# A change to a kernel

A Trainium2 kernel in raw Bass. Each change is traced through the code before it is run; then its result is given, and at the end why.

## The inputs

From the reference program:

~~~python
D_MODEL = 1024
BATCH = 1
SEQ = 1024
DEPTH = 4
DEC_BATCH = 8
DEC_SEQ = 1
PAST_LEN = 1024
PAGE_SIZE = 128
N_MIXERS = 3
N_RET = (DEPTH + 2) // 3
N_DIFF = (DEPTH + 1) // 3
N_LRU = DEPTH // 3
RET_HEADS = 4
RET_DK = 256
RET_DV = 512
RET_QK = RET_HEADS * RET_DK
RET_V = RET_HEADS * RET_DV
RET_CHUNK = 128
DIFF_HEADS = 8
DIFF_DK = 64
DIFF_DV = 2 * DIFF_DK
DIFF_QK = DIFF_HEADS * 2 * DIFF_DK
DIFF_V = DIFF_HEADS * DIFF_DV
Q_BLOCK = 128
LRU_WIDTH = 1536
LRU_BLOCKS = 12
LRU_BW = LRU_WIDTH // LRU_BLOCKS
CONV_W = 4
LRU_C = 8.0
NORM_EPS = 1e-6
kernel_name = 'hybrid_ret_diffattn_rglru_step'
~~~

The reference program's inputs, by name, type and shape:

~~~text
x_prompt: float32 [1, 1024, 1024]
x_sample: float32 [8, 1, 1024]
state_ret: float32 [2, 8, 4, 256, 512]
cache_k: float32 [1, 80, 128, 8, 128]
cache_v: float32 [1, 80, 128, 8, 128]
page_table: int32 [8, 8]
state_lru_h: float32 [1, 8, 1536]
state_lru_conv: float32 [1, 8, 3, 1536]
norm_g: float32 [4, 1024]
ret_w_in: float32 [2, 1024, 6144]
ret_w_out: float32 [2, 2048, 1024]
diff_w_in: float32 [1, 1024, 4096]
diff_q_gain: float32 [1, 64]
diff_k_gain: float32 [1, 64]
diff_lam_q1: float32 [1, 64]
diff_lam_k1: float32 [1, 64]
diff_lam_q2: float32 [1, 64]
diff_lam_k2: float32 [1, 64]
diff_sub_gain: float32 [1, 128]
diff_w_out: float32 [1, 1024, 1024]
lru_w_in: float32 [1, 1024, 3072]
lru_conv_w: float32 [1, 4, 1536]
lru_conv_b: float32 [1, 1536]
lru_wa: float32 [1, 12, 128, 128]
lru_ba: float32 [1, 1536]
lru_wx: float32 [1, 12, 128, 128]
lru_bx: float32 [1, 1536]
lru_lambda: float32 [1, 1536]
lru_w_out: float32 [1, 1536, 1024]
~~~

## The kernel

This version passes the check below. Parts that the changes do not touch are left out, as marked.

~~~python
from contextlib import ExitStack
import math
import numpy as np
import concourse.bass as bass
from concourse import mybir
P = 128
D_MODEL = 1024
SEQ = 1024
NS = 8
T = SEQ + NS
KT = D_MODEL // P
CHUNKS = [(0, 384), (384, 384), (768, 264)]
# ... lines 13 to 17 left out
RH, RDK, RDV = 4, 256, 512
# ... lines 19 to 21 left out
RET_UNITS = RH * RU_IN + RU_OUT
DH, DV = 8, 128
PAGES = 8
LAM_INIT = 0.8 - 0.6 * math.exp(-0.3 * 1)
DIFF_IN, DIFF_OUT = 32, 8
LRU_W, LRU_B = 1536, 12
LRU_IN, LRU_OUT = 24, 16
# ... lines 29 to 33 left out
AX = mybir.AxisListType
# ... lines 35 to 56 left out
        self.eng, self.sem, self.n, self.off = eng, sem, 0, 0
# ... lines 58 to 62 left out
        self.at, self.per = self.n, per
        self.off = (i - start) * per
    def done(self, rounds):
        assert self.n - self.at == self.per, (self.n - self.at, self.per)
        self.n = self.at + self.per * rounds
        self.off = 0
class Pos:
    def __init__(self, base, i=0, per=0):
        self.base, self.i, self.per = base, i, per
    def at(self, k):
        return self.base + k if self.per == 0 else self.i * self.per + (self.base + k)
    def half(self, k):
        return (self.base + k) // 2 if self.per == 0 else self.i * (self.per // 2) + (self.base + k) // 2
class Arena:
    def __init__(self, ap, size):
        self.ap, self.size, self.at = ap, size, 0
    def take(self, *shape):
        n = int(np.prod(shape))
        assert self.at + n <= self.size, f"arena: {self.at + n} of {self.size}"
        v = self.ap[:, self.at:self.at + n]
        self.at += n
        names = "abcd"[:len(shape)]
        if len(shape) > 1:
            kw = {names[i]: shape[i] for i in range(1, len(shape))}
            v = v.rearrange(f"p ({' '.join(names)}) -> p {' '.join(names)}", **kw)
        return v
UNIT_AT = [0, RET_UNITS, RET_UNITS + DIFF_IN + DIFF_OUT, RET_UNITS + DIFF_IN + DIFF_OUT + LRU_IN + LRU_OUT]
# ... lines 90 to 94 left out
def trunk(nc, A, LAYERS=4):
    ctx = ExitStack()
    with ctx:
        def sb(name, shape, dt=F32):
            return ctx.enter_context(nc.sbuf_tensor(name, shape, dt))
        def sem(name):
            return ctx.enter_context(nc.semaphore(name))
# ... lines 102 to 107 left out
        ident, ones = sb("ident", [P, P]), sb("ones", [P, P])
# ... lines 109 to 141 left out
        def hold(eng, x):
            eng.sem_inc(held[x], 1)
# ... lines 144 to 149 left out
        def split_hi(act, unit, raw, j, kt=KT):
# ... lines 151 to 153 left out
        def split_lo(pool, unit, j, kt=KT):
            pool.wait_ge(w_hi, unit.at(j) + 1)
            pool.tensor_tensor(Wl[:, j % 2, 0:kt * P], wraw[:, j % 2, 0:kt * P],
                               Wh[:, j % 2, 0:kt * P].bitcast(F32), ALU.subtract).then_inc(w_lo, 1)
            pool.wait_ge(w_lo, unit.at(j) + 1)
            pool.sem_inc(raw_free, 1)
        def unit_bank(j, c):
            return bank[(j + c) % 2]
        def unit_chunk(pe, unit, j, c, f, kt=KT, ks=None, new_h=False):
# ... lines 163 to 201 left out
        def norm_pe(pe, layer, c):
# ... lines 203 to 207 left out
            nc.tensor.matmul(NB[:, 0:w], ones[:, :], ss[:, c0:c0 + w], start=True, stop=True).then_inc(nrm_ps, 1)
# ... lines 209 to 261 left out
        def residual_dve(dve, unit, j, m, c, final, sqb, sqn):
# ... lines 263 to 266 left out
            nc.vector.tensor_tensor(x, unit_bank(j, c)[:, 0:w], x, ALU.add).then_inc(unit_ev, 1)
# ... lines 268 to 277 left out
        al = arena()
# ... lines 279 to 285 left out
        def input_sp(sp):
            sp.sem_inc(raw_free, CR)
# ... lines 288 to 338 left out
        def input_dve(dve, ch):
            nc.vector.memset(ones[:, :], 1.0).then_inc(const_ms, 1)
# ... lines 341 to 401 left out
        al = arena()
# ... lines 403 to 449 left out
        CREDITS = [(x, 1) for x in (r_tr, r_te, r_sc, r_sd, r_qd, r_o, r_st, r_su, r_sq, r_rs, r_on,
# ... lines 451 to 454 left out
        def done(n):
            return n + 2
        def ret_sp(sp, lay):
# ... lines 458 to 464 left out
            def value_rows(h, bs):
                n8, ntr = Pos(8 * RH * j_, h, 8), Pos(RTR * RH * j_, h, RTR)
                if 0 in bs:
# ... lines 468 to 470 left out
                    sp.wait_ge(r_vst, Pos(RH * j_, h, 1).at(0) * 16 + 16)
                for b in bs:
                    if b >= 4:
                        sp.wait_ge(r_sn, done(n8.at(b - 4)))
                    sp.dma_start(vbr[:, b % 4, :], v_d[b:b + 1, :].to_broadcast([P, RDV])).then_inc(r_vld[b % 4], 16)
# ... lines 476 to 629 left out
        def ret_pe(pe, lay):
            f = FILL_AT[lay]
            with pe.Fori(0, RH) as h:
                unit, raw, n1, n8, ntr = ret_places(lay, h)
                for s in range(36):
# ... lines 635 to 691 left out
                    if t == 10:
                        pe.wait_ge(r_fs, done(n1.at(0)))
                        for d in range(4):
                            last = nc.tensor.matmul(SC[:, 160:160 + NS], ones[:, :], sq_s[:, d, :], start=(d == 0),
                                                    stop=(d == 3))
                        last.then_inc(r_fin, 1)
        def ret_act(act, lay):
            j_ = lay // 3
            with act.Fori(0, RH) as h:
                unit, raw, n1, n8, ntr = ret_places(lay, h)
                n2, n4, n6 = (Pos(x * RH * j_, h, x) for x in (2, 4, 6))
                for s in range(36):
# ... lines 704 to 726 left out
                    for b in (range(4) if s == 12 else [t] if 4 <= t < NS else []):
                        act.wait_ge(r_sst[b % 4], n2.at(b // 4) * 16 + 16)
# ... lines 729 to 732 left out
                    if 0 <= t - 2 < NBLK:
                        r = t - 2
                        act.wait_ge(r_tr, done(ntr.at(18 + r)))
                        act.wait_ge(r_on_st[r % 2], n4.at(r // 2) * 16 + 16)
# ... lines 737 to 746 left out
                    if 0 <= t - 1 < NS:
                        b = t - 1
                        act.wait_ge(r_hc, n1.at(0) * 16 + 16)
                        act.wait_ge(r_sld[b % 4], n2.at(b // 4) * 16 + 16)
# ... lines 751 to 770 left out
        def ret_dve(dve, ch, lay):
            with dve.Fori(0, RH) as h:
                unit, raw, n1, n8, ntr = ret_places(lay, h)
                n2 = Pos(2 * RH * (lay // 3), h, 2)
                ch.loop(h, 0, RCH)
                for s in range(36):
# ... lines 777 to 793 left out
                    if 0 <= t - 1 < NBLK:
# ... lines 795 to 800 left out
                        else:
                            dve.wait_ge(r_su, prior(n8.at(r)))
                            nc.vector.scalar_tensor_tensor(St[:, 0, :], St[:, 0, :], gamC, SB0[:, :], ALU.mult, ALU.add)
                            nc.vector.scalar_tensor_tensor(St[:, 1, :], St[:, 1, :], gamC, SB1[:, :], ALU.mult,
                                                           ALU.add).then_inc(r_su, 1)
# ... lines 806 to 808 left out
                    if 0 <= t < NBLK:
# ... lines 810 to 813 left out
                        nc.vector.tensor_tensor(qdT[:, t % 2, :, :], qT[:, :, t * P:(t + 1) * P],
                                                qdec.rearrange("p (x n) -> p x n", x=1).to_broadcast([P, 2, P]),
                                                ALU.mult).then_inc(r_qd, 1)
                    if 0 <= t - 1 < NS:
                        b = t - 1
                        dve.wait_ge(r_vld[b % 4], n2.at(b // 4) * 16 + 16)
                        dve.wait_ge(r_sg, done(n8.at(b)))
                        for x in range(2):
                            last = nc.vector.scalar_tensor_tensor(sring[:, b % 4, x, :], vbr[:, b % 4, :],
                                                                  kT[:, x, SEQ + b:SEQ + b + 1], sring[:, b % 4, x, :],
                                                                  ALU.mult, ALU.add)
# ... lines 825 to 830 left out
                    if t == 11:
                        dve.wait_ge(r_fin, done(n1.at(0)))
                        rsqrt(dve, ch, SC[:, 160:160 + NS], 1.0 / RDV, rs_s[:, :], nt)
                        nc.vector.tensor_tensor(so[:, :, :], so[:, :, :],
                                                rs_s[:, :].rearrange("p (x n) -> p x n", x=1).to_broadcast([P, 4, NS]),
                                                ALU.mult).then_inc(r_fo, 1)
            ch.done(RH)
        def ret_pool(pool, lay):
            with pool.Fori(0, RH) as h:
                unit = Pos(UNIT_AT[lay], h, RU_IN)
                for j in range(RU_IN):
                    split_lo(pool, unit, j + 1)
        PG = PAGES * P
        TX = SEQ + P
        al = arena()
# ... lines 846 to 851 left out
        kring, vring = al.take(2, PG), al.take(2, PG)
        prod = al.take(TX)
        dgst = al.take(2, WMAX)
# ... lines 855 to 860 stand in the diff
        lamv = sc2[:, 0, 0, 0:256].rearrange("p (a d) -> p a d", a=4)
        lam2, negl = al.take(2), al.take(1)
        ptab = al.take(NS * PAGES)
        ppk = al.take(3 * NS)
        assert A["cache_k"].shape[1] <= 128 and PAGES <= 9
        rsk, rsn, ktmp = al.take(18), al.take(18), al.take(2, 18)
        stok, sbt = al.take(2, PAGES, NS), al.take(PAGES)
        pTs = al.take(9 * NS)
# ... lines 869 to 876 left out
        DTR, DOB = bank[4], bank[5]
# ... lines 878 to 880 left out
        d_tr, d_te = sem("d_tr"), sem("d_te")
        d_kn = sem("d_kn")
        d_qs = sem("d_qs")
        d_t3, d_ns, d_nr, d_nn, d_ng = (sem(x) for x in ("d_t3", "d_ns", "d_nr", "d_nn", "d_ng"))
        d_qst, d_qb = sem("d_qst"), sem("d_qb")
# ... lines 886 to 891 stand in the diff
        d_o, d_sq, d_rs, d_on = sem("d_o"), sem("d_sq"), sem("d_rs"), sem("d_on")
        d_th = sem("d_th")
        d_gst, d_ost = sems("d_gst", 2), sems("d_ost", 2)
# ... lines 895 to 901 stand in the diff
        SLABS = {5: [0], 6: [1, 2], 7: [3, 4], 8: [5], 9: [6, 7]}
# ... lines 903 to 909 stand in the diff
            for s in range(12):
                if attn:
                    out += [("V", x) for x in V_AT.get(s, [])]
                if attn and 1 <= s <= 8:
                    out += [("B", s - 1, x) for x in range((s - 1) // 4 + 1)]
                if proj:
# ... lines 916 to 922 stand in the diff
        class Round:
            def __init__(self, i, proj, attn, dyn):
                uses = diff_uses(proj, attn)
                self.i, self.proj, self.attn = i, proj, attn
                def pos(base, per):
                    return Pos(base, i, per) if dyn else Pos(base + per * i)
                self.unit = pos(UNIT_AT[1], 4)
                self.n1, self.n2, self.n3, self.n4, self.n8 = (pos(0, x) for x in (1, 2, 3, 4, 8))
                self.p1, self.p4, self.p8, self.p16 = (pos(-x, x) for x in (1, 4, 8, 16))
                self.base = Pos(DN0 - DN, i, DN) if dyn else Pos(0 if i == 0 else DN0 + (i - 1) * DN)
                self.tr = lambda *use: self.base.at(uses.index(use))
        def diff_rounds(eng, body, ch=None):
            body(Round(0, True, False, False))
            with eng.Fori(1, DH) as i:
                if ch is not None:
                    ch.loop(i, 1, DCH_PER)
                body(Round(i, True, True, True))
            if ch is not None:
                ch.done(DH - 1)
            body(Round(DH, False, True, False))
        def diff_sp(sp):
            win, wout = A["diff_w_in"][0], A["diff_w_out"][0]
            def weights(h, j):
                load_w(sp, Pos(RAW_AT[1], h, 4), j, w_block(win, 0, KT, h * P + COLS[j] * D_MODEL))
            def slab(cache, ring, ld, used, n8, h, b):
                sp.wait_ge(used, n8.at(b) + 1)
                hold(sp, "sp")
                for p in range(PAGES):
# ... lines 951 to 957 left out
            def query_rows(r):
                sp.wait_ge(d_qs, done(r.n2.at(0)))
                sp.dma_start(q_d, qtk[0:NS, SEQ:TX]).then_inc(d_qst, 16)
                sp.wait_ge(d_qst, r.n1.at(0) * 16 + 16)
                sp.dma_start(qb[:, :, :].rearrange("p b d -> p (b d)"),
# ... lines 963 to 969 stand in the diff
                        slab(A["cache_k"], kring, d_kld, d_ku, r.n8, i, x)
                    if what == "Q" and r.proj:
                        query_rows(r)
                    if what == "W" and r.proj:
                        weights(i, x)
                    if what == "N" and r.proj and not last_proj:
                        weights(i + 1, x)
                    if what == "N" and last_proj:
                        load_w(sp, Pos(RAW_AT[1] + 32), x, w_block(wout, 0, KT, x * P))
# ... lines 979 to 986 left out
            sp.dma_start(gqb, A["diff_q_gain"].to_broadcast([P, 64])).then_inc(d_ld, 16)
            sp.dma_start(gkb, A["diff_k_gain"].to_broadcast([P, 64])).then_inc(d_ld, 16)
            for x, name in enumerate(("diff_lam_q1", "diff_lam_k1", "diff_lam_q2", "diff_lam_k2")):
                sp.dma_start(lamv[:, x, :], A[name].to_broadcast([P, 64])).then_inc(d_ld, 16)
# ... lines 991 to 993 left out
            body(Round(0, True, False, False))
            with sp.Fori(1, DH - 1) as i:
                body(Round(i, True, True, True))
            body(Round(DH - 1, True, True, False), True)
            body(Round(DH, False, True, False))
            out_sp(sp, 1, wout, UNIT_AT[1] + 32, RAW_AT[1] + 32, [(4, 0)], diff_stage_wait, loaded=2,
                   after=lru_setup_sp if LAYERS > 2 else None)
        def diff_stage_wait(sp, lay):
            for x in range(2):
                sp.wait_ge(d_gst[x], 16 * DH * (2 - x) + 16)
                sp.wait_ge(d_ost[x], 16 * 4 * DH + 16)
            for x in (d_kst, d_vst, d_sst):
                sp.wait_ge(x, 16 * DH + 16)
            sp.wait_ge(d_rows, 32 * DH + 16)
            sp.wait_ge(d_sfo, done(DH - 1))
            sp.wait_ge(d_te, done(DN0 + (DH - 1) * DN + len(diff_uses(False, True)) - 1))
        def diff_pe(pe):
            def body(r):
                def bank_free(*use):
                    pe.wait_ge(d_te, prior(r.tr(*use)))
                def scores(t):
                    pe.wait_ge(d_mx, prior(r.p16.at(2 * t)))
                    W = (t + 1) * P
                    for a in range(0, W, 512):
                        e = min(W, a + 512)
                        for m in range(2):
                            last = nc.tensor.matmul(SSC[m][:, a:e], qf[64 * m:64 * m + 64, t * P:(t + 1) * P],
                                                    kf[64 * m:64 * m + 64, a:e], start=True, stop=True)
                            if e == W:
                                last.then_inc(d_sc, 1)
                def probs(tb, half):
                    bank_free("B", tb, half)
                    for y in range(min(4, tb + 1 - 4 * half)):
                        b = 4 * half + y
                        last = nc.tensor.transpose(DTR[:, y * P:(y + 1) * P], sc2[:, tb % 2, 0, b * P:(b + 1) * P],
                                                   ident[:, :])
                    last.then_inc(d_tr, 1)
                for s in range(12):
                    if r.attn and s < NBLK:
                        if s == 0:
# ... lines 1034 to 1046 stand in the diff
                        pe.wait_ge(d_pc, done(r.p8.at(s - 1)))
                        probs(s - 1, 0)
                    if r.attn and NBLK // 2 < s <= NBLK:
                        probs(s - 1, 1)
                    if r.proj:
                        unit_chunk(pe, r.unit, s // NC_, s % NC_, FILL_AT[1], ks=range(KT // 2, KT))
                        for x in T1_AT.get(s, []):
# ... lines 1054 to 1057 left out
                            for b, w in blocks_of(cs):
                                o = b * P - c0
                                last = nc.tensor.transpose(DTR[0:w, o:o + P], hraw[:, x % 2, o:o + w], ident[:, :])
                            last.then_inc(d_tr, 1)
                        if s in T2_AT:
                            x = T2_AT[s]
                            pe.wait_ge(d_kn, done(r.n2.at(x)))
                            if r.attn:
# ... lines 1066 to 1070 left out
                    if r.attn and 1 <= s <= NBLK:
                        tb = s - 1
                        pe.wait_ge(d_te, done(r.tr("B", tb, tb // 4)))
                        pe.wait_ge(d_on, prior(r.p8.at(tb)))
                        for b in range(tb + 1):
                            last = nc.tensor.matmul(DOB[:, 0:P], pT[:, tb % 2, b, :], vf[:, b, :], start=(b == 0),
                                                    stop=(b == tb))
                        last.then_inc(d_o, 1)
                    if r.attn and 2 <= s <= 9:
# ... lines 1080 to 1086 stand in the diff
                    if r.proj and s == 9:
                        pe.wait_ge(d_t2e, done(r.n2.at(1)))
                        pe.wait_ge(d_sb, done(r.n1.at(0)))
                        hold(pe, "pe")
                        for m in range(2):
                            for p in range(PAGES):
# ... lines 1093 to 1095 left out
                if r.proj:
# ... lines 1097 to 1099 left out
                    for p in range(PAGES):
                        nc.tensor.transpose(DTR[:, p * NS:(p + 1) * NS], es[0:NS, 0, p * P:(p + 1) * P],
                                            ident[0:NS, 0:NS])
                    nc.tensor.matmul(DTR[:, 64:72], ones[0:NS, :], diagw[0:NS, :], start=True, stop=True)\
                      .then_inc(d_tr, 1)
            diff_rounds(pe, body)
            out_pe(pe, 1, UNIT_AT[1] + 32, [(4, 0)], LAST == 1)
        def diff_act(act):
# ... lines 1108 to 1111 left out
            def t1_copy(r, x):
# ... lines 1113 to 1116 left out
                act.wait_ge(d_tr, done(r.tr("T1", x)))
                if x == K0:
                    act.wait_ge(d_kst, r.n1.at(0) * 16 + 16)
                    act.wait_ge(d_rows, r.n2.at(0) * 16 + 16)
                if x == V0:
                    act.wait_ge(d_vst, r.n1.at(0) * 16 + 16)
                if cs == 2:
                    rows = {0: qtk[0:NS, SEQ:TX], 1: ktk[0:NS, SEQ:TX], 3: vs8[0:NS, :]}[js]
                    act.activation(rows, DTR[0:NS, 256:384], ACT.Copy)
                if x == 11:
                    act.activation(vsf, hraw[:, 1, 256:264], ACT.Copy)
                act.activation(dst[:, c0:c0 + nb * P], DTR[:, 0:nb * P], ACT.Copy).then_inc(d_te, 1)
                if x in (2, 5):
                    act.wait_ge(d_te, done(r.tr("T1", x)))
                    act.sem_inc(d_t3, 1)
            def body(r):
# ... lines 1133 to 1138 left out
                for s in range(12):
                    j, c = divmod(s, NC_)
                    c0, w = CHUNKS[c]
                    for x in V_AT.get(s, []) if r.attn else []:
                        act.wait_ge(d_tr, done(r.tr("V", x)))
# ... lines 1144 to 1150 stand in the diff
                            act.wait_ge(d_tr, done(r.tr("B", tb, half)))
                            nb = min(4, tb + 1 - 4 * half)
                            act.activation(pT[:, tb % 2, 4 * half:4 * half + nb, :].rearrange("p b t -> p (b t)"),
                                           DTR[:, 0:nb * P], ACT.Copy).then_inc(d_te, 1)
                    if r.attn and 2 <= s <= 9:
                        act.wait_ge(d_rs, done(r.p8.at(s - 2)))
                        if s > 2:
                            act.wait_ge(d_tr, done(r.tr("D", s - 3)))
                        act.activation(donb, DOB[:, 0:P], ACT.Copy, scale=drs).then_inc(d_on, 1)
                    if r.attn and s < NBLK:
                        W = (s + 1) * P
                        act.wait_ge(d_nm, done(r.p8.at(s)))
                        for m in range(2):
                            act.activation(sc2[:, s % 2, m, 0:W], sc2[:, s % 2, m, 0:W], ACT.Exp,
                                           bias=nm2[:, s % 2, m:m + 1], accum_out=l2[:, s % 2, m:m + 1]).then_inc(d_ex, 1)
                    if r.proj:
# ... lines 1167 to 1170 left out
                        if j != 2:
                            if s == 9:
                                act.wait_ge(unit_ev, ev_val(r.unit.at(2), 2))
                            if s < 2:
                                act.wait_ge(d_tr, r.base.at(0) + 1)
                            else:
                                act.wait_ge(d_tr, done(r.tr("T1", {9: 5, 10: 5}.get(s, s - 2))))
                            act.activation(hraw[:, s % 2, 0:w], src, ACT.Copy).then_inc(unit_ev, 1)
                        else:
                            act.wait_ge(d_gst[c % 2], (r.n1.at(0) if c == 1 else r.n2.at(c // 2)) * 16 + 16)
                            act.activation(dgst[:, c % 2, 0:w], src, ACT.Tanh, scale=0.5).then_inc(d_th, 1)
                        for x in T1_AT.get(s, []):
# ... lines 1183 to 1186 left out
                        if s in T2_AT:
                            x = T2_AT[s]
                            act.wait_ge(d_t2, done(r.n2.at(x)))
                            act.activation((qf, kf)[x], SSC[x], ACT.Copy).then_inc(d_t2e, 1)
                        if s == 9:
                            act.wait_ge(d_kn, done(r.n2.at(1)))
# ... lines 1193 to 1197 left out
                    if r.attn and 1 <= s <= NBLK:
                        act.wait_ge(d_o, done(r.p8.at(s - 1)))
                        act.activation(junk, DOB[:, 0:P], ACT.Square, accum_out=dsq).then_inc(d_sq, 1)
                    if r.attn and 2 <= s <= 9:
                        tb = s - 2
                        act.wait_ge(d_tr, done(r.tr("D", tb)))
                        act.wait_ge(d_ost[tb % 2], r.p4.at(tb // 2) * 16 + 16)
                        act.activation(donst[:, tb % 2, :], DTR[:, 0:P], ACT.Copy, scale=sgf).then_inc(d_te, 1)
                        act.wait_ge(d_te, done(r.tr("D", tb)))
                        act.dma_start(on_d[bass.ds(i - 1, 1), :, tb * P:(tb + 1) * P].rearrange("a p t -> (a p) t"),
                                      donst[:, tb % 2, :]).then_inc(d_ost[tb % 2], 16)
                    if r.proj and s == 10:
                        act.wait_ge(d_snm, done(r.n1.at(0)))
                        for m in range(2):
                            act.activation(es[0:NS, m, :], SSC[m][0:NS, :], ACT.Exp, bias=snm[0:NS, m:m + 1],
                                           accum_out=sl[0:NS, m:m + 1])
                        for m in range(2):
# ... lines 1215 to 1221 stand in the diff
                if r.proj:
                    t1_copy(r, 11)
                    act.wait_ge(d_te, done(r.tr("T1", 11)))
# ... lines 1225 to 1228 left out
            diff_rounds(act, body)
            out_act(act, 1, UNIT_AT[1] + 32, RAW_AT[1] + 32, [(4, 0)], LAST == 1)
        DCH_PER = 183
        def diff_dve(dve, ch):
# ... lines 1233 to 1235 left out
            ch.link(nc.vector.tensor_copy(pk, ids[:, :, 0:PAGES:3]))
            for y in (1, 2):
                n = (PAGES - y + 2) // 3
                last = nc.vector.scalar_tensor_tensor(pk[:, :, 0:n], ids[:, :, y:PAGES:3], float(128 ** y), pk[:, :, 0:n],
                                                      ALU.mult, ALU.add)
# ... lines 1241 to 1246 left out
            nc.vector.tensor_reduce(lam2, prod[:, 0:P].rearrange("p (a d) -> p a d", a=2), AX.X, ALU.add)\
# ... lines 1248 to 1253 left out
            ch.link(nc.vector.scalar_tensor_tensor(negl, lam2[:, 1:2], -LAM_INIT, lam2[:, 0:1], ALU.add, ALU.subtract))
            dve.sem_inc(d_set, 1)
            def max_scores(r, t, m):
                W = (t + 1) * P
                dve.wait_ge(d_sc, done(r.p16.at(2 * t + m)))
                if m == 0 and t >= 2:
                    dve.wait_ge(d_tr, done(r.tr("B", t - 2, (t - 2) // 4)))
                hold(dve, "dve")
                nc.vector.tensor_tensor_reduce(
                    out=sc2[:, t % 2, m, 0:W], in0=SSC[m][:, 0:W], in1=strip[:, SEQ - W:SEQ], scale=1.0,
                    scalar=-1e30, op0=ALU.add, op1=ALU.max, accum_out=mx2[:, t % 2, m:m + 1]).then_inc(d_mx, 1)
            def combine(r, tb):
                W = (tb + 1) * P
# ... lines 1267 to 1271 left out
                nc.vector.scalar_tensor_tensor(sc2[:, tb % 2, 0, 0:W], sc2[:, tb % 2, 1, 0:W], ratio,
                                               sc2[:, tb % 2, 0, 0:W], ALU.mult, ALU.add).then_inc(d_pc, 1)
            def norm(r, x):
                dve.wait_ge(d_ns, done(r.n2.at(x)))
                nc.vector.tensor_reduce(rsk[:, 0:16], nsq[0].rearrange("p (g d) -> p g d", d=64), AX.X, ALU.add)
                nc.vector.tensor_reduce(rsk[:, 16:18], nsq[1].rearrange("p (g d) -> p g d", d=64), AX.X, ALU.add)\
                  .then_inc(d_nr, 1)
                dve.wait_ge(d_nr, done(r.n2.at(x)))
                dve.wait_ge(d_kn, prior(r.n2.at(x)))
                rsqrt(dve, ch, rsk, 1.0 / 64, rsn, ktmp, d_nn)
            def body(r):
                if r.attn:
                    ch.link(nc.vector.tensor_scalar(strip, strip, 0.5, None, ALU.mult))
                if r.proj:
                    ch.link(nc.vector.tensor_scalar(sbt, sbt, 0.5, None, ALU.mult))
                for s in range(12):
                    if r.attn and s < NBLK:
                        max_scores(r, s, 0)
                    if r.attn and 1 <= s <= EARLY:
                        combine(r, s - 1)
                    if r.attn and 2 <= s <= 9:
                        tb = s - 2
                        dve.wait_ge(d_sq, done(r.p8.at(tb)))
                        d0 = rl0[:, tb % 2:tb % 2 + 1]
                        ch.link(nc.vector.scalar_tensor_tensor(dx, dsq, d0, d0, ALU.mult, ALU.mult))
                        dve.wait_ge(d_on, prior(r.p8.at(tb)))
                        rsqrt(dve, ch, dx, 1.0 / DV, drs, rnt)
                        nc.vector.tensor_tensor(drs, drs, d0, ALU.mult).then_inc(d_rs, 1)
                    if r.attn and s < NBLK:
                        max_scores(r, s, 1)
# ... lines 1302 to 1308 stand in the diff
                        nc.vector.tensor_tensor(osq2, osm, osm, ALU.mult).then_inc(d_ssq, 1)
                    if r.proj:
                        if 6 <= s <= 8:
                            c = s - 6
                            w = CHUNKS[c][1]
                            dve.wait_ge(d_th, done(r.n3.at(c)))
                            dve.wait_ge(unit_ev, ev_val(r.unit.at(2), c) - 1)
                            nc.vector.scalar_tensor_tensor(dgst[:, c % 2, 0:w], dgst[:, c % 2, 0:w], 1.0,
                                                           unit_bank(2, c)[:, 0:w], ALU.add, ALU.mult)\
# ... lines 1318 to 1323 stand in the diff
                            ch.link(nc.vector.tensor_tensor(prod[0:NS, 0:P], qtk[0:NS, SEQ:TX], ktk[0:NS, SEQ:TX],
                                                            ALU.mult))
                            ch.link(nc.vector.tensor_reduce(sself[0:NS, :],
                                                            prod[0:NS, 0:P].rearrange("p (g d) -> p g d", d=64),
                                                            AX.X, ALU.add))
                        for b in SLABS.get(s, []):
                            if b == 0:
                                dve.wait_ge(d_qb, r.n1.at(0) * 16 + 16)
                            dve.wait_ge(d_kld[b % 2], (r.n4.at(b // 2) * PAGES) * 16 + 16 * PAGES)
                            ch.link(nc.vector.tensor_tensor(
                                prod[:, 0:PG].rearrange("p (g d) -> p g d", g=PAGES),
                                kring[:, b % 2, :].rearrange("p (g d) -> p g d", g=PAGES),
                                qb[:, b, :].rearrange("p (a d) -> p a d", a=1)
                                .to_broadcast([P, PAGES, P]), ALU.mult))
                            nc.vector.tensor_reduce(stok[:, :, :, b].rearrange("p m g -> p g m"),
                                                    prod[:, 0:PG].rearrange("p (g m d) -> p g m d", g=PAGES, m=2),
                                                    AX.X, ALU.add).then_inc(d_ku, 1)
                            dve.wait_ge(d_ku, r.n8.at(b) + 3)
                        if s in NORM_AT:
                            norm(r, NORM_AT.index(s))
                        if s == 9:
                            for m in range(2):
                                last = nc.vector.tensor_tensor(stok[:, m, :, :], stok[:, m, :, :],
                                                               sbt.rearrange("p (g a) -> p g a", a=1)
                                                               .to_broadcast([P, PAGES, NS]), ALU.add)
                            last.then_inc(d_sb, 1)
                    if r.proj and s == 10:
                        dve.wait_ge(d_st, done(r.n1.at(0)))
                        nc.vector.tensor_reduce(smx[0:NS, 0:1], SSC[0][0:NS, :], AX.X, ALU.max)
                        ch.link(nc.vector.tensor_reduce(smx[0:NS, 1:2], SSC[1][0:NS, :], AX.X, ALU.max))
# ... lines 1354 to 1356 left out
                        ch.link(nc.vector.tensor_tensor(sl[0:NS, :], sl[0:NS, :], sef[0:NS, :], ALU.add))
# ... lines 1358 to 1360 left out
                        ch.link(nc.vector.tensor_scalar(wself[0:NS, :], sef[0:NS, 1:2], sl[0:NS, 1:2], None, ALU.mult))
                        ch.link(nc.vector.scalar_tensor_tensor(wself[0:NS, :], sef[0:NS, 0:1], sl[0:NS, 0:1],
                                                               wself[0:NS, :], ALU.mult, ALU.add))
# ... lines 1364 to 1370 stand in the diff
                        rsqrt(dve, ch, fsum, 1.0 / DV, ors, ont)
                        nc.vector.scalar_tensor_tensor(osm, osm, sgf, ors, ALU.mult, ALU.mult).then_inc(d_sfo, 1)
                if r.proj:
                    dve.wait_ge(d_tr, done(r.tr("P")))
                    nc.vector.tensor_copy(pTs, DTR[:, 0:72]).then_inc(d_te, 1)
                    dve.wait_ge(d_te, done(r.tr("P")))
# ... lines 1377 to 1387 stand in the diff
                        pool.wait_ge(d_nr, prior(n2.at(j)))
                        pool.tensor_tensor(nsq[1], v[:, SEQ:TX], v[:, SEQ:TX], ALU.mult)
                        pool.tensor_tensor(nsq[0], v[:, 0:SEQ], v[:, 0:SEQ], ALU.mult).then_inc(d_ns, 1)
                        pool.wait_ge(d_nn, done(n2.at(j)))
                        for x, (ga_, ge) in enumerate(((16, 18), (0, 16))):
                            part = g3[:, ga_:ge, :]
                            pool.tensor_tensor(part, part, rsn[:, ga_:ge].rearrange("p (g a) -> p g a", a=1)
                                               .to_broadcast([P, ge - ga_, 64]), ALU.mult).then_inc(d_ng, 1)
# ... lines 1396 to 1401 stand in the diff
        OH, OC, OHS, OCS = 0, 1, 4, 12
        al = arena()
        xpad = al.take(3 + SEQ)
        xcv, gtr, gti, ga, gm, hb, lg, pb = (al.take(T) for _ in range(8))
        al.at = LRU_STAGE + 2 * KT * WMAX
# ... lines 1407 to 1423 left out
        CREDITS += [(x, 1) for x in (l_xc, l_tg, l_at, l_m, l_sq, l_h, l_th, l_pr)] + [(l_gt, 12)]
        CREDITS += [(x, 16) for x in (l_hst,)]
        LU, LF = UNIT_AT[2], FILL_AT[2]
        def lru_at(n):
            return (Pos(LU, n, 2), Pos(0, n, 1), Pos(0, n, 2), Pos(0, n, 3), Pos(0, n, 6))
# ... lines 1429 to 1435 left out
        def lru_setup_sp(sp):
            rows = 0
            for name in ("state_lru_conv", "state_lru_h", "lru_conv_w", "lru_conv_b", "lru_ba", "lru_bx", "lru_lambda"):
                src = {"state_lru_conv": lambda a: a[0].rearrange("b r w -> (b r) w"),
                       "state_lru_h": lambda a: a[0], "lru_conv_w": lambda a: a[0]}.get(name, lambda a: a)(A[name])
# ... lines 1441 to 1444 left out
        def lru_sp(sp):
            win, wout = A["lru_w_in"][0], A["lru_w_out"][0]
            def weights(n):
                for j in range(2):
                    load_w(sp, Pos(LU, n, 2), j, w_block(win, 0, KT, n * P + j * LRU_W))
# ... lines 1450 to 1457 left out
            with sp.Fori(0, LRU_B // 2 - 1) as i:
# ... lines 1459 to 1468 left out
        def lru_pe(pe):
# ... lines 1470 to 1474 left out
            def block(n, slot, pair):
                unit, n1, n2, n3, n6 = lru_at(n)
# ... lines 1477 to 1488 left out
            with pe.Fori(0, LRU_B // 2) as i:
# ... lines 1490 to 1498 left out
        def lru_act(act):
            act.wait_ge(l_z, 1)
            act.activation(sp_[1], sp_[1], ACT.Exp).then_inc(l_z, 1)
            def block(n):
                unit, n1, n2, n3, n6 = lru_at(n)
# ... lines 1504 to 1534 left out
            with act.Fori(0, LRU_B) as n:
# ... lines 1536 to 1551 left out
        def lru_dve(dve, ch):
# ... lines 1553 to 1560 left out
            ch.link(nc.vector.tensor_scalar(s, z, 2.0, None, ALU.add))
# ... lines 1562 to 1565 left out
            for k in range(17, 2, -2):
                ch.link(nc.vector.scalar_tensor_tensor(p, p, 1.0 / k, q, ALU.add, ALU.mult))
            ch.link(nc.vector.scalar_tensor_tensor(p, p, 1.0, s, ALU.add, ALU.mult))
            ch.link(nc.vector.tensor_scalar(neg, neg, 0.0, 0.5, ALU.max, ALU.mult))
            ch.link(nc.vector.tensor_tensor(p, p, neg, ALU.add))
# ... lines 1571 to 1573 left out
            dve.sem_inc(l_set, 1)
            def block(n):
                unit, n1, n2, n3, n6 = lru_at(n)
# ... lines 1577 to 1584 left out
                for k in range(4):
                    tap = lp[:, LW + k:LW + k + 1]
                    src_s = cs[:, :, k] if k < 3 else xs8
                    if k == 0:
                        nc.vector.tensor_scalar(xcv[:, SEQ:T], src_s, tap, lp[:, LB:LB + 1], ALU.mult, ALU.add)
                        ins = nc.vector.tensor_scalar(xcv[:, 0:SEQ], xpad[:, 0:SEQ], tap, lp[:, LB:LB + 1], ALU.mult,
                                                      ALU.add)
                    else:
                        nc.vector.scalar_tensor_tensor(xcv[:, SEQ:T], src_s, tap, xcv[:, SEQ:T], ALU.mult, ALU.add)
                        ins = nc.vector.scalar_tensor_tensor(xcv[:, 0:SEQ], xpad[:, k:k + SEQ], tap, xcv[:, 0:SEQ],
                                                             ALU.mult, ALU.add)
# ... lines 1596 to 1598 left out
                def g_mul(c):
# ... lines 1600 to 1602 left out
                    nc.vector.scalar_tensor_tensor(lg[:, c0:c0 + w], lg[:, c0:c0 + w], 1.0,
                                                   unit_bank(1, c)[:, 0:w], ALU.add, ALU.mult).then_inc(unit_ev, 1)
# ... lines 1605 to 1608 left out
                nc.vector.scalar_tensor_tensor(gm, gm, 1.0, gtr, ALU.add, ALU.mult).then_inc(l_m, 1)
# ... lines 1610 to 1626 left out
            dve.sem_inc(l_oev, 1)
# ... lines 1628 to 1642 left out
        def _(sp):
            for x, n in CREDITS:
                sp.sem_inc(x, n)
            sp.sem_inc(unit_ps, CR_PS)
            sp.sem_inc(unit_ev, CR)
# ... lines 1648 to 1723 left out
~~~

## The check

Each version is built for the chip and then run in the instruction-level simulator with its race detector on. The run must end, and the outputs must be finite and agree with the reference within bounds. A version can fail by a data race, a semaphore race, a deadlock, NaN or inf, wrong values, a read of memory that it has not written, or a refusal by the build. The simulator fills memory that was never written with NaN and refuses most reads of bytes that still belong to an earlier tile. The race detector takes semaphore waits and drains, with what follows from them, as order. Queue order serves between TensorE's matmuls and transposes, except in the row-tile case below; on another engine it does not order a compute instruction's write after an earlier compute instruction's read, whatever the distance. It also counts as data races, when nothing orders them, two engines on one PSUM bank and 32-partition quadrant, reads included; two matmuls from different row tiles of one tiling mode into one bank and quadrant; and two Pool instructions in which different Q7 cores both read or both write the same 16 partitions, the cores being counted from each operand's start partition. A wait on an engine's compute instruction covers its earlier compute instructions. Most reads of SBUF or PSUM bytes last written under another tensor's name are refused, padding included.

## Change 1, to the kernel above

~~~diff
--- before.py
+++ after.py
@@ -855,6 +855,7 @@
         donst = al.take(2, P)
         donb, junk = al.take(P), al.take(P)
         vs8 = al.take(P)
+        vsum = al.take(2, P)
         qb = al.take(NS, P)
         gqb, gkb = al.take(64), al.take(64)
         sgf = al.take(1)
@@ -886,6 +887,7 @@
         d_t2, d_t2e = sem("d_t2"), sem("d_t2e")
         d_kld, d_vld = sems("d_kld", 2), sems("d_vld", 2)
         d_ku, d_vu = sem("d_ku"), sem("d_vu")
+        d_vw = sem("d_vw")
         d_sb, d_st, d_snm, d_sex, d_spc = sem("d_sb"), sem("d_st"), sem("d_snm"), sem("d_sex"), sem("d_spc")
         d_ssq, d_sfo = sem("d_ssq"), sem("d_sfo")
         d_sc, d_mx, d_nm, d_ex, d_pc = sem("d_sc"), sem("d_mx"), sem("d_nm"), sem("d_ex"), sem("d_pc")
@@ -895,7 +897,7 @@
         d_kst, d_vst, d_sst, d_rows = sem("d_kst"), sem("d_vst"), sem("d_sst"), sem("d_rows")
         CREDITS += [(x, 1) for x in (d_qs, d_t3, d_ns, d_nr, d_nn, d_ng, d_tr, d_te, d_kn, d_t2, d_t2e, d_sb, d_st, d_snm, d_sex, d_spc, d_ssq, d_sfo,
                                      d_sc, d_mx, d_nm, d_ex, d_pc, d_o, d_sq, d_rs, d_on, d_th)]
-        CREDITS += [(x, 2) for x in (d_ku, d_vu)]
+        CREDITS += [(x, 2) for x in (d_ku, d_vu)] + [(d_vw, 1)]
         CREDITS += [(x, 16) for x in (*d_gst, *d_ost, d_kst, d_vst, d_sst, d_rows)]
         Q0, K0, G0, V0 = 0, 3, 6, 9
         COLS = (0, 1, 3, 2)
@@ -903,7 +905,9 @@
         T1_AT = {1: [0], 2: [1], 3: [2], 4: [3], 5: [4], 6: [5], 10: [9], 11: [10, 11]}
         EARLY = 5
         NORM_AT = (4, 7)
-        V_AT = {0: [0], 1: [1], 2: [2], 3: [3], 4: [4], 5: [5], 6: [6], 7: [7]}
+        V_AT = {3: [0, 1], 5: [2, 3], 7: [4, 5], 9: [6, 7]}
+        VSUM_AT = {2: [0, 1], 4: [2, 3], 6: [4, 5], 8: [6, 7]}
+        VW_AT = ((0, 1, 2, 3), (4, 5), (6, 7))
         T2_AT = {8: 0, 9: 1}
         def diff_uses(proj, attn):
             out = []
@@ -916,7 +920,7 @@
                     out += [("T1", x) for x in T1_AT.get(s, [])]
                 if attn and 2 <= s <= 9:
                     out.append(("D", s - 2))
-                if attn and s == 9:
+                if attn and s == 10:
                     out.append(("F",))
             return out + [("P",)] * proj
         DN0, DN = len(diff_uses(True, False)), len(diff_uses(True, True))
@@ -963,7 +967,7 @@
                              q_d.rearrange("(a b) d -> a (b d)", a=1).to_broadcast([P, NS * P])).then_inc(d_qb, 16)
             def body(r, last_proj=False):
                 i = r.i
-                for what, x in (("V", 0), ("V", 1), ("K", 0), ("K", 1), ("W", 2), ("V", 2), ("W", 3), ("V", 3), ("V", 4), ("V", 5), ("V", 6), ("N", 0), ("V", 7), ("Q", 0), ("K", 2), ("K", 3), ("K", 4), ("K", 5), ("K", 6), ("N", 1), ("K", 7)):
+                for what, x in (("V", 0), ("V", 1), ("K", 0), ("K", 1), ("W", 2), ("V", 2), ("W", 3), ("V", 3), ("V", 4), ("V", 5), ("Q", 0), ("V", 6), ("N", 0), ("V", 7), ("K", 2), ("K", 3), ("K", 4), ("K", 5), ("K", 6), ("N", 1), ("K", 7)):
                     if what == "V" and r.attn:
                         slab(A["cache_v"], vring, d_vld, d_vu, r.p8, i - 1, x)
                     if what == "K" and r.proj:
@@ -1034,13 +1038,10 @@
                             pe.wait_ge(d_te, r.base.at(0) + 1)
                         scores(s)
                     for x in V_AT.get(s, []) if r.attn else []:
-                        pe.wait_ge(d_vld[x % 2], (r.p4.at(x // 2) * PAGES) * 16 + 16 * PAGES)
+                        pe.wait_ge(d_vu, r.p8.at(x) + 3)
                         bank_free("V", x)
-                        for p in range(PAGES):
-                            last = nc.tensor.matmul(DTR[:, 0:1], vring[:, x % 2, p * P:(p + 1) * P],
-                                                    pTs[:, p * NS + x:p * NS + x + 1], start=(p == 0),
-                                                    stop=(p == PAGES - 1))
-                        last.then_inc(d_tr, 1)
+                        nc.tensor.matmul(DTR[:, 0:1], vsum[:, x % 2, :], ones[:, 0:1], start=True, stop=True)\
+                          .then_inc(d_tr, 1)
                     if r.proj:
                         unit_chunk(pe, r.unit, s // NC_, s % NC_, FILL_AT[1], ks=range(0, KT // 2))
                     if r.attn and 1 <= s <= NBLK:
@@ -1080,7 +1081,7 @@
                         pe.wait_ge(d_on, done(r.p8.at(s - 2)))
                         bank_free("D", s - 2)
                         nc.tensor.transpose(DTR[:, 0:P], donb, ident[:, :]).then_inc(d_tr, 1)
-                    if r.attn and s == 9:
+                    if r.attn and s == 10:
                         pe.wait_ge(d_ssq, done(r.p1.at(0)))
                         bank_free("F")
                         nc.tensor.matmul(DTR[:, 0:NS], ones[:, :], osq2, start=True, stop=True).then_inc(d_tr, 1)
@@ -1144,7 +1145,6 @@
                         if x == 0:
                             act.wait_ge(d_sst, r.p1.at(0) * 16 + 16)
                         act.activation(osm[:, x:x + 1], DTR[:, 0:1], ACT.Copy).then_inc(d_te, 1)
-                        act.sem_inc(d_vu, 1)
                     if r.attn and 1 <= s <= NBLK:
                         tb = s - 1
                         for half in range(tb // 4 + 1):
@@ -1215,7 +1215,7 @@
                             last = act.activation(sef[0:NS, m:m + 1], sself[0:NS, m:m + 1], ACT.Exp,
                                                   bias=snm[0:NS, m:m + 1])
                         last.then_inc(d_sex, 1)
-                    if r.attn and s == 10:
+                    if r.attn and s == 11:
                         act.wait_ge(d_sfo, done(r.p1.at(0)))
                         act.dma_start(on_d[bass.ds(i - 1, 1), :, SEQ:T].rearrange("a p t -> (a p) t"), osm)\
                            .then_inc(d_sst, 16)
@@ -1302,7 +1302,7 @@
                         dve.wait_ge(d_mx, done(r.p16.at(2 * s + 1)))
                         nc.vector.tensor_scalar(nm2[:, s % 2, :], mx2[:, s % 2, :], -1.0, None, ALU.mult)\
                           .then_inc(d_nm, 1)
-                    if r.attn and s == 8:
+                    if r.attn and s == 9:
                         dve.wait_ge(d_te, done(r.tr("V", 7)))
                         ch.link(nc.vector.tensor_tensor(vsf, vsf, pTs[:, 64:72], ALU.mult))
                         ch.link(nc.vector.tensor_tensor(osm, osm, vsf, ALU.add))
@@ -1318,6 +1318,11 @@
                               .then_inc(unit_ev, 1)
                     if r.attn and EARLY <= s < NBLK:
                         combine(r, s)
+                    for x in VSUM_AT.get(s, []) if r.attn else []:
+                        dve.wait_ge(d_vw, done(r.p8.at(x)))
+                        dve.wait_ge(d_tr, done(r.tr("V", x - 2)) if x >= 2 else r.base.at(0) + 1)
+                        nc.vector.tensor_reduce(vsum[:, x % 2, :], vring[:, x % 2, :].rearrange("p (g d) -> p d g", d=P),
+                                                AX.X, ALU.add).then_inc(d_vu, 1)
                     if r.proj:
                         if s == 8:
                             dve.wait_ge(d_kn, done(r.n2.at(1)))
@@ -1364,7 +1369,7 @@
                         nc.vector.tensor_scalar(diagw[0:NS, :], ident[0:NS, 0:NS], wself[0:NS, :], None, ALU.mult)
                         nc.vector.scalar_tensor_tensor(es[0:NS, 0, :], es[0:NS, 0, :], sl[0:NS, 0:1], es[0:NS, 1, :],
                                                        ALU.mult, ALU.add).then_inc(d_spc, 1)
-                    if r.attn and s == 9:
+                    if r.attn and s == 10:
                         dve.wait_ge(d_tr, done(r.tr("F")))
                         nc.vector.tensor_copy(fsum, DTR[:, 0:NS]).then_inc(d_te, 1)
                         dve.wait_ge(d_te, done(r.tr("F")))
@@ -1377,11 +1382,20 @@
             diff_rounds(dve, body, ch)
             out_dve(dve, ch, 1, UNIT_AT[1] + 32, [(4, 0)], LAST == 1, 0.5)
         def diff_pool(pool):
-            with pool.Fori(0, DH) as h:
-                unit, n2, n4 = Pos(UNIT_AT[1], h, 4), Pos(0, h, 2), Pos(0, h, 4)
+            def weigh(r, x):
+                pool.wait_ge(d_te, r.base.at(0) + 1)
+                pool.wait_ge(d_vld[x % 2], (r.p4.at(x // 2) * PAGES) * 16 + 16 * PAGES)
+                v3 = vring[:, x % 2, :].rearrange("p (g d) -> p g d", d=P)
+                pool.tensor_tensor(v3, v3, pTs[:, x:x + (PAGES - 1) * NS + 1:NS].rearrange("p (g a) -> p g a", a=1)
+                                   .to_broadcast([P, PAGES, P]), ALU.mult).then_inc(d_vw, 1)
+            def body(r):
+                unit, n2, n4 = r.unit, r.n2, r.n4
                 for j in range(4):
-                    split_lo(pool, unit, j + 1)
-                    if j in (0, 1):
+                    if r.proj:
+                        split_lo(pool, unit, j + 1)
+                    for x in VW_AT[j] if r.attn and j < 3 else ():
+                        weigh(r, x)
+                    if r.proj and j in (0, 1):
                         v, gain = ((qtk, gqb), (ktk, gkb))[j]
                         g3 = v.rearrange("p (g d) -> p g d", d=64)
                         pool.wait_ge(d_t3, done(n2.at(j)))
@@ -1396,6 +1410,7 @@
                             pool.wait_ge(d_ng, done(n4.at(2 * j + x)))
                             pool.tensor_tensor(part, part, gain.rearrange("p (a d) -> p a d", a=1)
                                                .to_broadcast([P, ge - ga_, 64]), ALU.mult).then_inc((d_qs, d_kn)[x], 1)
+            diff_rounds(pool, body)
             out_pool(pool, 1, UNIT_AT[1] + 32, [(4, 0)], LAST == 1)
         LC0, LH0, LW, LB, LBA, LBX, LY, LNY = 0, 24, 32, 36, 37, 38, 39, 40
         NPAR, NOUT = 40, 36
~~~

### Trace

1. Hunks in order.
- New `vsum = al.take(2, P)`: 256 fp32 per partition, which shifts the later `al` offsets.
- New semaphore `d_vw` with credit 1.
- `V_AT` becomes {3:[0,1], 5:[2,3], 7:[4,5], 9:[6,7]}. `VSUM_AT` and `VW_AT` are new.
- Use `F` goes from s=9 to s=10 in `diff_uses`, PE and DVE.
- SP order: `("Q", 0)` now comes before `("V", 6)`.
- PE: eight matmuls over `vring`/`pTs` become one over `vsum` and `ones[:, 0:1]` into `DTR`.
- ACT: `act.sem_inc(d_vu, 1)` is removed, and the `osm` DMA goes from s=10 to s=11.
- DVE: the `osm` block goes from s=8 to s=9, and `vsum` reductions are added, incrementing `d_vu`.
- Pool: `weigh` multiplies `vring` in place by `pTs`, and the body goes under `diff_rounds`.

2. Arithmetic. The old sum was over page g and token of vring[tok, g*128+d] * pTs[tok, g*8+x]. `weigh` slices `pTs` from x to x+57 in steps of 8, which is eight elements; for x=7 the last is 63, inside 72. `"p (g d) -> p d g"` with a reduction over X gives [P,128]. The matmul `vsum.T @ ones[:,0:1]` gives [128,1]. The value is the same, up to rounding.

3. Operand legality. Pool touches `vring` and `pTs`, both SBUF arena views. The DVE reduction is SBUF to SBUF. The matmul operands are fp32 SBUF and the output is one column of one bank. The arena gains 1 KiB per partition; its size and several takes lie in omitted lines, so no total can be formed.

4. Semaphore `d_vw`. In round i, `p8.at(x)` is 8(i-1)+x. After weigh x the value is 1+8(i-1)+x+1, and DVE waits for `done` = 8(i-1)+x+2. For i=1, x=0 that is 2; for i=8, x=7 it is 65, and the credit plus 64 increments gives 65.

5. Semaphore `d_vu`, credit 2. After vsum x it is 8(i-1)+x+3, exactly PE's `r.p8.at(x) + 3`. SP waits for `n8.at(b)+1`, which is vsum b-2 complete. Slab 2 of round 1 waits for 3, which is vsum 0. Does the DMA overwrite `vring` while Pool still works on it? No: vsum x follows `d_vw` for x.

6. Slots of `vsum`. For x>=2 DVE waits for `d_tr` of V x-2, so PE has read the slot. For x=0,1 it waits for `r.base.at(0) + 1`, meaning every use of the earlier rounds has its `d_tr`, V 6 and V 7 among them. The first PE read comes after the first write through `d_vu`.

7. `pTs`. Pool waits for `d_te` at `r.base.at(0) + 1`, which includes the previous `P` evacuation by DVE. `P` of this round overwrites `pTs`. PE no longer reads it, so what holds the write until Pool is done? DVE waited for `d_vw` of x=7 at s=8. DVE's own read of columns 64:72 is under `ch.link` at s=9, and DVE later waits for `d_tr` of `F`, which follows `d_ssq`.

8. DTR order. At each s the list is V, B, T1, D, F. PE at s=9 issues V 6, V 7, then D 7; ACT evacuates in that order. At s=10 T1 9 comes first, then F; PE's F code stands after the projection part, and `bank_free("F")` makes it wait for ACT's copy. DVE evacuates F, and T1 10 at s=11 waits for that. In round 8 the list still ends with D 7, F, so `diff_stage_wait`'s last index still names F. PE, ACT and DVE do not meet in bank 4.

9. Deadlock at the start of a round. Pool: split 1, weigh 0 to 3, norm q. V0 and V1 load at once; DVE s=2 sums them, after both `max_scores` and `d_nm`, so PE and ACT can reach the end of s=2. SP then loads V2 (W3 needs only split 1) and V3. PE s=3 does V 0 and V 1, and DVE s=4 sums 2 and 3 before `norm(r, 0)`. Pool has weighed 2 and 3 before waiting for `d_nn`, so norm q proceeds.

10. Middle. V4 and V5 wait for vsum 2 and 3 (s=4). Q then waits for `d_qs`, from norm q. DVE s=5 slab 0 needs `d_qb`: with Q before V6 it is obtainable, since V6 waits for vsum 4 at DVE s=6. At s=6, vsum 4 and 5 stand before slabs 1 and 2. They need Pool's j=1 split 2 and weigh 4,5, done before norm k. V6, N0 (freed by split 2) and V7 then load, then K2, which slab 2 wants.

11. Late part. Norm k pairs with DVE s=7, whose slabs 3 and 4 need K3, K4, released by ku 1 and 2. Pool then does split 3 and weigh 6,7; DVE s=8 sums them after the gate multiply of c=2. Could split 3 need ACT at s=9, which waits for V 6? The line placing `split_hi` for block 3 is left out. Pool splits block j+1 during block j, and PE itself uses block 3 from s=9, so placement at s=6 to 8 is indicated; ACT's printed waits there need only DVE work before the s=8 sums. N1 needs split 3, which precedes weigh 6.

12. Moved Q. It writes `qb` early: are last round's slab reads over? `d_qs` of this round follows `d_nn` from DVE s=4, after those linked reads. The `q_d` rewrite follows DVE's earlier `d_qb` wait.

13. `osm` and `vsf`. ACT writes `osm` columns from s=3 after `d_sst`; the previous round's `d_sfo` was awaited by ACT before its DMA at s=11. DVE's s=9 block waits for `d_te` of V 7. ACT rewrites `vsf` after T1 11, whose bank wait follows F, which follows `d_ssq`. At s=10 DVE waits for `d_st` and the exponentials before F; PE's `d_st` work is at s=9 and ACT's T1 9 copy precedes its exponentials, so no cycle arises.

14. Counts in loops. The moved `ch.link` calls keep their number and the sums add none, so `DCH_PER = 183` still holds. Pool's rounds 0 to 7 project, giving the same 32 splits. In round 8 only `weigh` runs, with `p4`/`p8` static positions, before `out_pool`.

15. Same-engine neighbours. Pool's successive `weigh` writes to one slot are separated by vsum, SP and the DMA's `d_vld`. The next tenant of the arena waits for the last `d_te`, after all sums. All Pool operands start at partition 0, so its cores keep their own partitions.

16. Weighing. No fault was found. The riskiest access is Pool's in-place write of `vring`, closed by `dve.wait_ge(d_vw, done(r.p8.at(x)))` and SP's wait on `d_vu`. What remains is the unseen arena size and the unseen place of `split_hi`. The forecast is that it passes.

Verdict before the run: it passes the check (chance of passing: 80 in 100).

### Result

The version passed the check. It also gave the right result on a Trainium2 chip.

## Why change 1 passed

A near version deadlocked:

~~~text
DeadlockException: Deadlock detected!
simulate(): machine quiescent with 7 timeline(s) still parked — deadlock:
  Core 0: DVE waits for PL, PL waits for DVE.
  The program has branches, so an instruction said to be still to come may never run.
  Core 0: DVE is stuck at I-19523 (RegisterAlu, just before kernel.py:1324): d_vw (Sem191) is 4 and must be >= 5. PL I-22816 (TensorTensor, kernel.py:1389) adds 1 on each pass of its loop, and PL is stuck in that loop at I-22842; 15 more instructions would add to it.
[cut]
~~~

From that version to this one:

~~~diff
--- before.py
+++ after.py
@@ -908,5 +908,5 @@
         V_AT = {3: [0, 1], 5: [2, 3], 7: [4, 5], 9: [6, 7]}
         VSUM_AT = {2: [0, 1], 4: [2, 3], 6: [4, 5], 8: [6, 7]}
-        VW_AT = ((0, 1, 2), (3, 4, 5), (6, 7))
+        VW_AT = ((0, 1, 2, 3), (4, 5), (6, 7))
         T2_AT = {8: 0, 9: 1}
         def diff_uses(proj, attn):
@@ -968,5 +968,5 @@
             def body(r, last_proj=False):
                 i = r.i
-                for what, x in (("V", 0), ("V", 1), ("K", 0), ("K", 1), ("W", 2), ("V", 2), ("W", 3), ("V", 3), ("V", 4), ("V", 5), ("V", 6), ("N", 0), ("V", 7), ("Q", 0), ("K", 2), ("K", 3), ("K", 4), ("K", 5), ("K", 6), ("N", 1), ("K", 7)):
+                for what, x in (("V", 0), ("V", 1), ("K", 0), ("K", 1), ("W", 2), ("V", 2), ("W", 3), ("V", 3), ("V", 4), ("V", 5), ("Q", 0), ("V", 6), ("N", 0), ("V", 7), ("K", 2), ("K", 3), ("K", 4), ("K", 5), ("K", 6), ("N", 1), ("K", 7)):
                     if what == "V" and r.attn:
                         slab(A["cache_v"], vring, d_vld, d_vu, r.p8, i - 1, x)
~~~

It could most easily have broken in the queue orders that tie Pool, DVE and SP together. DVE at s=4 sums slabs 2 and 3 (`VSUM_AT`) before `norm(r, 0)`. Pool's norm of q waits for `d_nn`, which that norm supplies. `VW_AT = ((0, 1, 2, 3), (4, 5), (6, 7))` places weigh 3 ahead of the norm wait.

The near version had `((0, 1, 2), (3, 4, 5), (6, 7))`. In round 1 the credit and three weighs give `d_vw` = 1+3 = 4, while `done(r.p8.at(3))` is 3+2 = 5. This is the message's "is 4 and must be >= 5". DVE therefore never reaches the norm, and Pool, likely at its `d_nn` wait, never reaches weigh 3.

The second differing hunk removes another cycle, not run by itself. V 6 in round 1 waits for `d_vu` ≥ 7, reached by sum 4 at DVE s=6. Slab 0 at s=5 waits for `d_qb`, whose DMA the near version queued on SP behind V 6. `("Q", 0)` now stands before `("V", 6)`.

The deciding rule comes from the code and the message: each queue runs in order, so a wait must not depend on work that another engine has queued behind a wait of its own, when that second wait needs work queued behind the first.

The trace in hindsight. The forecast was right. Step 9 decided it: Pool weighs 2 and 3 before its norm wait; the near version weighed 2 there but not 3. Step 10 closed the second cycle through Q before V 6. The counts recomputed, `d_vw` 2 and 65, `d_vu` 3 for sum 0, and 32 splits, all hold.

Step 3's arena total and step 11's place of `split_hi` rested on left-out lines; step 13's `d_st` increment is also not printed. The pass settles that the arena fits and that no cycle arises there. Step 16 named the in-place `vring` write as the riskiest access, although the near version's run points to the ordering of step 9.

To carry over. When a stage moves to another in-order engine that also serves a handshake, list both queues and check that every item the consumer wants before the handshake is issued before the producer's wait in it. Do the same for DMA loads queued ahead of one the consumer needs sooner.
